# A change to a kernel

A Trainium2 kernel in Tile. Each change is traced through the code before it is run; then its result is given, and at the end why.

## The inputs

From the reference program:

~~~python
D_MODEL = 1024
BATCH = 1
SEQ = 1024
DEPTH = 2
N_A_LAYERS = DEPTH // 2
N_B_LAYERS = DEPTH - N_A_LAYERS
MLSTM_HEADS = 8
MLSTM_QK_DIM = D_MODEL // 2 // MLSTM_HEADS
MLSTM_V_DIM = D_MODEL // MLSTM_HEADS
MLSTM_CHUNK = 64
MLSTM_SPLITS = [MLSTM_HEADS * MLSTM_QK_DIM, MLSTM_HEADS * MLSTM_QK_DIM, MLSTM_HEADS * MLSTM_V_DIM,
                MLSTM_HEADS * MLSTM_V_DIM, MLSTM_HEADS, MLSTM_HEADS]
MLSTM_IN = sum(MLSTM_SPLITS)
FOX_HEADS = 16
FOX_HEAD_DIM = D_MODEL // FOX_HEADS
FOX_BLOCK = 128
D_FF = 2816
CONV_WIDTH = 3
EPS = 1e-6
kernel_name = 'hybrid_mlstm_fox_yoco_trunk'
_drawn_inputs = setup_inputs
def setup_inputs(seed: int = 0) -> dict:
    key = jax.random.key(seed)
    ks = jax.random.split(key, 24)
    D, H = D_MODEL, MLSTM_HEADS
    f32 = jnp.float32
    def nrm(k, shape, scale):
        return jax.random.normal(k, shape, f32) * scale
    def gain(k, shape):
        return 1.0 + 0.05 * jax.random.normal(k, shape, f32)
    x = jax.random.normal(ks[0], (BATCH, SEQ, D), f32)
    norm_mix_pre = gain(ks[1], (DEPTH, D))
    norm_mix_post = gain(ks[2], (DEPTH, D))
    norm_ffn_pre = gain(ks[3], (DEPTH, D))
    norm_ffn_post = gain(ks[4], (DEPTH, D))
    mlstm_w_in = nrm(ks[5], (N_A_LAYERS, D, MLSTM_IN), D ** -0.5)
    mlstm_b_gate = jnp.concatenate([
        nrm(ks[6], (N_A_LAYERS, H), 0.1),
        jax.random.uniform(ks[7], (N_A_LAYERS, H), f32, minval=3.0, maxval=6.0)], axis=-1)
    mlstm_norm = gain(ks[8], (N_A_LAYERS, H * MLSTM_V_DIM))
    mlstm_w_out = nrm(ks[9], (N_A_LAYERS, H * MLSTM_V_DIM, D), (H * MLSTM_V_DIM) ** -0.5)
    kv_norm = gain(ks[10], (D,))
    kv_w = nrm(ks[11], (D, 2 * D + FOX_HEADS), D ** -0.5)
    kv_b_f = jax.random.uniform(ks[12], (FOX_HEADS,), f32, minval=1.0, maxval=6.0)
    fox_w_qg = nrm(ks[13], (N_B_LAYERS, D, 2 * D), D ** -0.5)
    fox_w_out = nrm(ks[14], (N_B_LAYERS, D, D), D ** -0.5)
    ffn_w_up = nrm(ks[15], (DEPTH, D, 2 * D_FF), D ** -0.5)
    ffn_conv_w = nrm(ks[16], (DEPTH, CONV_WIDTH, 2 * D_FF), CONV_WIDTH ** -0.5)
    ffn_conv_b = nrm(ks[17], (DEPTH, 2 * D_FF), 0.02)
    ffn_w_down = nrm(ks[18], (DEPTH, D_FF, D), D_FF ** -0.5)
    return {'x': x, 'norm_mix_pre': norm_mix_pre, 'norm_mix_post': norm_mix_post,
            'norm_ffn_pre': norm_ffn_pre, 'norm_ffn_post': norm_ffn_post,
            'mlstm_w_in': mlstm_w_in, 'mlstm_b_gate': mlstm_b_gate, 'mlstm_norm': mlstm_norm,
            'mlstm_w_out': mlstm_w_out, 'kv_norm': kv_norm, 'kv_w': kv_w, 'kv_b_f': kv_b_f,
            'fox_w_qg': fox_w_qg, 'fox_w_out': fox_w_out, 'ffn_w_up': ffn_w_up,
            'ffn_conv_w': ffn_conv_w, 'ffn_conv_b': ffn_conv_b, 'ffn_w_down': ffn_w_down}
def setup_inputs(seed=0):
    import zlib
    import numpy as np
    out = dict(_drawn_inputs(seed))
    spreads = {}
    factors = {}
    for name, (base, spread) in spreads.items():
        noise = np.random.default_rng([zlib.crc32(name.encode()), seed]).standard_normal(out[name].shape)
        drawn = base * np.exp(spread * noise) if base else spread * noise
        out[name] = __import__('jax').numpy.asarray(drawn.astype(out[name].dtype))
    for name, factor in factors.items():
        out[name] = (out[name] * factor).astype(out[name].dtype)
    return out
~~~

## The kernel

This version passes the check below. Parts that the changes do not touch are left out, as marked.

~~~python
from contextlib import ExitStack
from functools import partial
import concourse.bass as bass
import concourse.tile as tile
from concourse import mybir
from concourse.masks import make_identity
from concourse._compat import with_exitstack
F32 = mybir.dt.float32
F32R = mybir.dt.float32r
BF16 = mybir.dt.bfloat16
I32 = mybir.dt.int32
AF = mybir.ActivationFunctionType
ALU = mybir.AluOpType
AX = mybir.AxisListType
PSUM = bass.MemoryType.PSUM
DRAM = bass.MemoryType.DRAM
P = 128
S = 1024
D = 1024
NT = S // P
ND = D // P
EPS = 1e-6
SEPS = 1e-3
NEG = -1e30
GUESS = float(0x5f3759df - (1 << 31))
NSLOT = 33
HOP = 120.0
PIECES = (8, 20, 26, 32, 38)
QUOTA = [(48, 56, 20, 20)] + [(33, 37, 33, 37)] * 6 + [(24, 24, 24, 24)]
WIDE = {14: 1032, 31: 1032, 0: 1088, 1: 1088, 2: 1088, 3: 1088, 15: 1088, 29: 1088}
class Core:
    def __init__(self, ctx, tc):
        self.tc = tc
        nc = self.nc = tc.nc
        self.arena = ctx.enter_context(tc.tile_pool(name="arena", bufs=1))
        c = self.const = ctx.enter_context(tc.tile_pool(name="const", bufs=1))
        self.dram = ctx.enter_context(tc.tile_pool(name="dram", bufs=1, space=DRAM))
        pp = ctx.enter_context(tc.tile_pool(name="psum", bufs=1, space=PSUM))
        self.ident = c.tile([P, P], F32, name="ident")
        make_identity(nc, self.ident)
        self.identb = c.tile([P, P], BF16, name="identb")
        nc.vector.tensor_copy(self.identb, self.ident)
        self.maskb = c.tile([P, P], BF16, name="maskb")
        nc.gpsimd.memset(self.maskb, 0.0)
        nc.gpsimd.affine_select(out=self.maskb, in_=self.maskb, pattern=[[-1, P]],
                                compare_op=ALU.is_ge, fill=NEG, base=0, channel_multiplier=1)
        self.xh = c.tile([P, ND, S], F32R, name="xh")
        self.xl = c.tile([P, ND, S], F32R, name="xl")
        self.eps = c.tile([P, 1], F32, name="eps")
        nc.gpsimd.memset(self.eps, EPS)
        self.junk = c.tile([P, 512], F32, name="junk")
        self.ring = c.tile([P, 64, 8], F32, name="ring")
        self.nring = 0
        self.slots = {}
        self.two = pp.tile([P, 1024], F32, name="two")
        self.b = [pp.tile([P, 512], F32, name=f"b{i}") for i in range(6)]
        self.count = {}
    def slot(self, i, dt):
        if self.slots.get(i, (None, None))[1] != dt:
            self.slots[i] = self.arena.tile([P, WIDE.get(i, 1024)], dt, tag=f"s{i}", name=f"s{i}"), dt
        return self.slots[i][0]
    def f(self, i, n=1024):
        return self.slot(i, F32)[:, :n]
    def r(self, i, n=1024):
        return self.slot(i, F32R)[:, :n]
    def wide(self, *banks):
        if not banks:
            return [(self.two, 0, 1024)]
        return [(self.b[i], 512 * n, 512 * n + 512) for n, i in enumerate(banks)]
    @staticmethod
    def at(wide, c, n=512):
        for v, lo, hi in wide:
            if lo <= c < hi:
                return v[:, c - lo:c - lo + n]
    def in_order(self):
        return self.tc.manual_schedule(engines={mybir.EngineType.PE})
    def turn(self, key, items):
        n = self.count.get(key, 0)
        self.count[key] = n + 1
        return items[n % len(items)]
    def bank(self, key, banks):
        i = self.turn(key, banks)
        return self.two[:, :512] if i < 0 else self.b[i]
    def stile(self, n):
        self.nring += 1
        return self.ring[:, self.nring % 64, :n]
    def rsqrt(self, v, h, n):
# ... lines 88 to 91 left out
        for _ in range(3):
# ... lines 93 to 98 left out
        return y
    def rms_scale(self, src, root=True):
        nc = self.nc
        ss, h = self.stile(1), self.stile(1)
        if not isinstance(src, list):
            src = [(src, 0, D)]
        for n, (part, a, b) in enumerate(src):
            acc = ss if n == 0 else self.stile(1)
            nc.scalar.activation(self.junk.bitcast(BF16)[:, a:b], part, AF.Square, accum_out=acc)
# ... lines 108 to 121 left out
    def split(self, hi, lo, src):
        self.nc.scalar.copy(hi, src)
        self.nc.vector.tensor_tensor(lo, src, hi, ALU.subtract)
    def transpose_split(self, h, hi, lo, banks):
        for b in range(2):
            tp = self.b[banks[b]].rearrange("p (d t) -> p d t", d=4)
            for d in range(4):
                e = 4 * b + d
                self.nc.tensor.transpose(tp[:, d], h[:, e * P:(e + 1) * P], self.ident)
            self.split(hi[:, 4 * b:4 * b + 4], lo[:, 4 * b:4 * b + 4], tp)
    def tail_a(self, z, y, res, t, gpost, store, root=True):
        nc = self.nc
        rs = self.rms_scale(y, root)
        for part, a, b in y if isinstance(y, list) else [(y, 0, D)]:
            nc.vector.scalar_tensor_tensor(z[:, a:b], part, rs, gpost[:, a:b], ALU.mult, ALU.mult)
        c = 608
        nc.gpsimd.tensor_tensor(res[:, c:], res[:, c:], z[:, c:], ALU.add)
        nc.vector.tensor_tensor(res[:, :c], res[:, :c], z[:, :c], ALU.add)
        nc.sync.dma_start(store[t * P:(t + 1) * P, :], res)
    def tail_b(self, h, z, g, root=True):
        rs = self.rms_scale(z, root)
        if g is None:
            self.nc.scalar.activation(h, z, AF.Copy, scale=rs)
        else:
            self.nc.vector.scalar_tensor_tensor(h, z, rs, g, ALU.mult, ALU.mult)
    def tail_c(self, h, t, banks):
        cols = slice(t * P, (t + 1) * P)
        self.transpose_split(h, self.xh[:, :, cols], self.xl[:, :, cols], banks)
    def bcast_row(self, tile_, row):
        self.nc.sync.dma_start(tile_, row.partition_broadcast(P))
    def load_w(self, w, ranges, gain, his, los, raws, later=None):
        nc = self.nc
        n = sum(b - a for a, b in ranges)
        nd = ND // len(his)
        wh, wl = [], []
        for j, (sh, sl, sr) in enumerate(zip(his, los, raws)):
            raw = self.f(sr, nd * n).rearrange("p (d c) -> p d c", d=nd)
            hi = self.r(sh, nd * n).rearrange("p (d c) -> p d c", d=nd)
            lo = self.r(sl, nd * n).rearrange("p (d c) -> p d c", d=nd)
            o = 0
            for a, b in ranges:
                nc.sync.dma_start(raw[:, :, o:o + b - a],
                                  w[j * nd * P:(j + 1) * nd * P, a:b].rearrange("(d p) c -> p d c", p=P))
                o += b - a
            todo = []
            if gain is not None:
                todo.append(partial(nc.gpsimd.tensor_tensor, raw, raw,
                                    gain[:, j * nd:j * nd + nd].unsqueeze(2).broadcast_to([P, nd, n]), ALU.mult))
            e = nd if later is None else 2
            todo += [partial(self.split, hi[:, i:i + e], lo[:, i:i + e], raw[:, i:i + e]) for i in range(0, nd, e)]
            if later is None:
                for do in todo:
                    do()
            else:
                later += todo
            wh += [hi[:, d] for d in range(nd)]
            wl += [lo[:, d] for d in range(nd)]
        return wh, wl
    def load_rows(self, w, d, gain, sh, sl, sr):
        nc = self.nc
        hi, lo, raw = self.r(sh), self.r(sl), self.f(sr)
        nc.sync.dma_start(raw, w[d * P:(d + 1) * P, :])
        if gain is None:
            self.split(hi, lo, raw)
        else:
            g = gain[:, d:d + 1]
            nc.scalar.activation(hi, raw, AF.Copy, scale=g)
            nc.vector.scalar_tensor_tensor(lo, raw, g, hi, ALU.mult, ALU.subtract)
        return hi, lo
    def acc(self, out, terms):
        n = len(terms)
        for i, (st, mv) in enumerate(terms):
            self.nc.tensor.matmul(out, st, mv, start=i == 0, stop=i == n - 1)
    def proj_T(self, ps, w, c, n=512):
        wh, wl = w
        cs = slice(c, c + n)
        self.acc(ps, [(st[d], mv[:, d, cs]) for d in range(ND)
                      for st, mv in ((wh, self.xh), (wh, self.xl), (wl, self.xh))])
    def proj(self, ps, t, w):
        wh, wl = w
        cols = slice(t * P, (t + 1) * P)
        self.acc(ps, [(st[:, d, cols], mv[d]) for d in range(ND)
                      for st, mv in ((self.xh, wh), (self.xh, wl), (self.xl, wh))])
    def out_steps(self, ps, t, w, k0, k1):
        cols = slice(t * P, (t + 1) * P)
        for kk in range(k0, k1):
            wh, wl = w[kk]
            sh, sl = self.xh[:, kk, cols], self.xl[:, kk, cols]
            for st, mv in ((sh, wh), (sh, wl), (sl, wh)):
                for c in (0, 512):
                    self.nc.tensor.matmul(self.at(ps, c), st, mv[:, c:c + 512],
                                          start=kk == 0 and st is sh and mv is wh, stop=kk == 7 and st is sl)
                yield
    def out_proj(self, ps, t, w, k0=0, k1=8):
        for _ in self.out_steps(ps, t, w, k0, k1):
            pass
    def log_sigmoid(self, z, n, tmp):
# ... lines 219 to 229 left out
        nc.vector.scalar_tensor_tensor(q, q, 1.0, s, ALU.add, ALU.mult)
        nc.vector.tensor_scalar(z, z, 0.0, None, ALU.min)
        nc.vector.scalar_tensor_tensor(z, q, -2.0, z, ALU.mult, ALU.add)
def conv_params(k, conv_w, conv_b, name, slot, i):
    nc = k.nc
    n = conv_b.shape[0] // P
    cp = k.const.tile([P, 4, n], F32, name=name)
    cr = k.f(slot, 512).rearrange("p (j c) -> p j c", j=4)[:n]
    nc.sync.dma_start(cr[:, 0:3], conv_w.rearrange("j (f p) -> f j p", p=P))
    nc.sync.dma_start(cr[:, 3], conv_b.rearrange("(f p) -> f p", p=P))
    ps = k.b[i][:, :4 * n].rearrange("p (j n) -> p j n", j=4)
    for j in range(4):
        nc.tensor.transpose(ps[:, j], cr[:, j], k.ident[:n, :n])
    nc.vector.tensor_copy(cp, ps)
    return cp
def mlstm(k, x, gpre, w_in, b_gate, hnorm, w_out, gpost, gnext, scr, x1, params, follow):
    nc = k.nc
    H = 8
# ... lines 248 to 255 left out
    k.bcast_row(bgb, b_gate)
    def v_tile(gi, t, w, n=256):
        ps = k.bank(*nat)[:, :n]
        k.proj(ps, t, w)
        s, j = k.turn("ve", [(s, j) for j in range(3) for s in (6, 7)])
        ve = k.f(s)[:, j * 258:(j + 1) * 258].rearrange("p (h e) -> p h e", h=2)
        nc.gpsimd.memset(ve[:, :, 128:129], 1.0)
        nc.scalar.copy(ve[:, :, 0:128], ps[:, 0:256].rearrange("p (h e) -> p h e", h=2))
        nc.sync.dma_start(scr["v"][t * P:(t + 1) * P, 2 * gi:2 * gi + 2, :], ve)
        if gi == 0:
            nc.vector.tensor_tensor(Gi[:, t], ps[:, 256:264], bgb[:, 0:8], ALU.add)
            nc.vector.tensor_tensor(Gf[:, t], ps[:, 264:272], bgb[:, 8:16], ALU.add)
    def v_weights(gi, his, los, raws):
        r = [(1024 + gi * 256, 1280 + gi * 256)]
        if gi == 0:
            r.append((3072, 3088))
        return k.load_w(w_in, r, None, his, los, raws)
    def o_tile(gi, t, w, *ring):
        ps = k.bank(*ring)[:, :256]
        k.proj(ps, t, w)
        j = k.turn("so", range(4))
        so = k.f(24)[:, j * 256:(j + 1) * 256]
        nc.scalar.activation(so, ps, AF.Tanh, scale=0.5)
        nc.gpsimd.tensor_scalar(so, so, 0.5, 0.5, ALU.mult, ALU.add)
        nc.sync.dma_start(scr["so"][t * P:(t + 1) * P, gi * 256:(gi + 1) * 256], so)
    def o_weights(gi, his, los, raws):
        return k.load_w(w_in, [(2048 + gi * 256, 2304 + gi * 256)], None, his, los, raws)
    def rows_of(src, slot, *banks):
        ps = k.wide(*banks)
        for t in range(NT):
            nc.tensor.transpose(k.at(ps, t * P, P)[:H], src[:, t, :], k.ident)
        r = k.f(slot)[:H]
        for part, a, b in ps:
            nc.vector.tensor_copy(r[:, a:b], part[:H])
        return r
    def chunked(r):
        return r.rearrange("h (c t) -> h c t", t=P)
# ... lines 293 to 341 left out
    gcols = k.const.tile([P, 3, NT, H], F32, name="gcols")
    cols = k.b[0][:, :3 * NT * H].rearrange("p (j c h) -> p j c h", j=3, c=NT)
# ... lines 344 to 347 left out
    decb = k.const.tile([P, 4, NT], F32, name="decb")
# ... lines 349 to 351 left out
    hn = k.const.tile([P, ND], F32, name="hn")
    nc.sync.dma_start(hn, hnorm.rearrange("(d p) -> p d", p=P))
    for gi, his, los, raws in ((2, (12, 13), (17, 18), (14, 16)), (3, (0, 1), (2, 3), (15, 29))):
# ... lines 355 to 358 left out
        sh, sl, sr = ((8, 10, 4), (9, 11, 5), (12, 17, 14), (13, 18, 16))[p]
# ... lines 360 to 377 left out
        sh, sl, sr = ((0, 2, 15), (1, 3, 29), (8, 10, 4), (9, 11, 5))[p]
# ... lines 379 to 391 left out
    def four(a):
        return a.rearrange("p (r t) -> p r t", r=4)
# ... lines 394 to 398 left out
        qk, qn = k.f((19, 20)[e]), k.f((21, 22)[e])
# ... lines 400 to 418 left out
    def scores(c, o):
        for j in range(2):
            sp = four(k.b[j])
            rows = slice(j * 64, (j + 1) * 64)
            for p in range(4):
                nc.tensor.matmul(sp[:, p], o["kc"][rows, p], o["qc"][rows, p], start=True, stop=True)
            nc.vector.tensor_tensor(pm[:, j], sp, o["rb"][:, j], ALU.mult)
    def update(c, o, ps):
# ... lines 427 to 431 left out
        for p in ps:
            U = k.b[p % 2]
# ... lines 434 to 475 left out
    def gate(c):
        nc.sync.dma_start(so, scr["so"][c * P:(c + 1) * P])
    def heads(c, num, rs):
        for p in range(4):
            for j in range(2):
                hd = 2 * p + j
                nc.vector.scalar_tensor_tensor(hs[:, hd * P:(hd + 1) * P], num[p, j][:, 0:128],
                                               rs[:, hd:hd + 1], so[:, hd * P:(hd + 1) * P], ALU.mult, ALU.mult)
        if 0 < c < NT - 1:
            gate(c + 1)
    def turn_heads(c):
        k.tail_c(hs, c, (2, 3))
    def turn_next(c):
        k.tail_c(k.f(28), c, (0, 1))
    w = []
    def out_weights(*slots):
        for ss in slots:
            w.append(k.load_rows(w_out, len(w), hn, *ss))
    def res_of(c):
        return k.f((24, 27)[c % 2])
    def project(c, between, cut=7):
        y = k.wide() if c < NT - 1 else k.wide(4, 5)
        nc.sync.dma_start(res_of(c), x[c * P:(c + 1) * P, :])
        k.out_proj(y, c, w, 0, cut)
        between()
        k.out_proj(y, c, w, cut, 8)
        k.tail_a(k.f(28), y, res_of(c), c, k.f(32), x1, False)
        k.tail_b(k.f(28), res_of(c), k.f(30), False)
# ... lines 504 to 514 left out
    def o2(*ts):
        for t in ts:
            o_tile(2, t, ow[2], "nat2", (-1, 5))
    def o3(*ts):
        for t in ts:
            o_tile(3, t, ow[3], "nat3", (-1,))
# ... lines 521 to 527 left out
        nd = numerators(0, cur)
# ... lines 529 to 536 left out
        nd = numerators(1, nxt)
# ... lines 538 to 549 left out
            def between():
                turn_heads(i)
                turn_next(i - 2)
# ... lines 553 to 557 left out
        for _ in range(12):
            next(follow)
        project(NT - 1, lambda: turn_next(NT - 2), 8)
        for _ in range(84):
            next(follow)
        turn_next(NT - 1)
def ffn(k, m, w_up, cps, layer, w_down, gpost, src, dst, follow):
    nc = k.nc
    NF = 22
    G = 2
    LAST = 4
    cp = cps[layer]
    seen = [0] * NT
    def yacc(t):
        return k.f(m["Y"][t])
    def cv():
        return k.f(k.turn("cv", m["C"]))
    def weights(f, part):
        col = part * NF + f
        sh, sl = m["W"][(2 * f + part) % 3]
        return k.load_w(w_up, [(col * P, (col + 1) * P)], None, (sh,), (sl,), (k.turn("raw", m["R"]),))
    us = [k.wide(2, 3), k.wide(4, 5)]
    def up(part, w, c, n):
        wh, wl = w
        cs = slice(c, c + n)
        for d in range(ND):
            for i, (st, mv) in enumerate(((wh, k.xh), (wh, k.xl), (wl, k.xh))):
                nc.tensor.matmul(k.at(us[part], c, n), st[d], mv[:, d, cs], start=d == 0 and i == 0 and c % 512 == 0,
                                 stop=d == ND - 1 and i == 2 and c + n in (512, S))
                yield
    def conv(f, part):
        col = part * NF + f
        u = us[part]
        y = cv()
        for v, a, b in u:
            nc.scalar.activation(y[:, a:b], v, AF.Identity, bias=cp[:, 3, col:col + 1], scale=cp[:, 2, col:col + 1])
        for j in (1, 2):
            for v, a, b in u:
                e = min(b + j, S)
                nc.vector.scalar_tensor_tensor(y[:, a + j:e], v[:, :e - a - j], cp[:, 2 - j, col:col + 1], y[:, a + j:e],
                                               ALU.mult, ALU.add)
        return y
    def wdown(f):
        sh, sl = m["W"][(2 * NF - 3 + f - (NF - 2)) % 3] if f >= NF - 2 else k.turn("wd", (m["D"][0:2], m["D"][2:4]))
        return k.load_rows(w_down, f, None, sh, sl, k.turn("raw", m["R"]))
    def act(f):
        return m["W"][(2 * NF - 1) % 3] if f == NF - 1 else k.turn("at", (m["A"][0:2], m["A"][2:4], m["A"][4:6]))
    def down(items, t, part=None, ps=None):
        cs = slice(t * P, (t + 1) * P)
        ps = ps or k.wide(*k.turn("y", ((), (0, 1))))
        for n, (ah, al, wh, wl) in enumerate(items):
# ... lines 609 to 627 left out
    for f in range(NF):
# ... lines 629 to 638 left out
        nc.vector.tensor_tensor(y, g, y, ALU.mult)
        sh, sl = act(f)
        ah, al = k.r(sh), k.r(sl)
        k.split(ah, al, y)
        if prev is not None:
            for t in range(NT):
                down(prev, t)
            prev = None
        cur.append((ah, al, *wdown(f)))
        if len(cur) == G and f < NF - LAST:
            prev, cur = cur, []
    gpb = k.f(m["G"])
    k.bcast_row(gpb, gpost)
    def finish(t):
        res = k.f(m["C"][t % 3])
        nc.sync.dma_start(res, src[t * P:(t + 1) * P, :])
        k.tail_a(yacc(t), yacc(t), res, t, gpb, dst)
        if follow is not None:
            k.tail_b(yacc(t), res, None)
    def turn(t):
        k.tail_c(yacc(t), t, (2, 3))
    with k.in_order():
        early = [down(cur, t, False) for t in range(2)]
        for t in range(NT):
            if t < 2:
                down(cur, t, True, early[t])
            else:
                down(cur, t)
            finish(t)
            if follow is not None and t >= 3:
                turn(t - 3)
            if follow is not None and t == 6:
                next(follow)
        if follow is not None:
            for x in (0, -5, 0, -6, 0, 0, -7):
                if x:
                    turn(-x)
                else:
                    next(follow)
def fox(k, kv_w, kv_b, w_qg, w_out, kv_norm, gpre, gpost, gnext, scr, src, dst, follow):
    nc, tc = k.nc, k.tc
    H = 16
    gains = k.const.tile([P, 2, ND], F32, name="gains")
    nc.sync.dma_start(gains[:, 0], kv_norm.rearrange("(d p) -> p d", p=P))
    nc.sync.dma_start(gains[:, 1], gpre.rearrange("(d p) -> p d", p=P))
    bfb = k.const.tile([P, H], F32, name="bfb")
    k.bcast_row(bfb, kv_b)
    F = k.const.tile([P, NT, H], F32, name="F")
    def v_weights(gi, his, los, raws):
        r = [(1024 + gi * 256, 1280 + gi * 256)]
        if gi == 0:
            r.append((2048, 2064))
        return k.load_w(kv_w, r, gains[:, 0], his, los, raws)
    def v_tile(gi, t, w, banks):
        n = 256 if gi else 272
        ps = k.bank("fnat%d" % len(banks), banks)[:, :n]
        k.proj(ps, t, w)
        s, j = k.turn("fve", ((28, 0), (30, 0), (28, 1), (30, 1)))
        vf = k.r(s)[:, j * 512:(j + 1) * 512]
        ve = vf.rearrange("p (a b e) -> p a b e", a=2, b=4)
        pv = ps[:, 0:256].rearrange("p (a b e) -> p a b e", a=2, b=2)
        nc.scalar.copy(ve[:, :, 0:4:3], pv)
        nc.vector.tensor_tensor(ve[:, :, 1:3], pv, ve[:, :, 0:4:3], ALU.subtract)
        nc.sync.dma_start(scr["v"][t * P:(t + 1) * P, gi * 512:(gi + 1) * 512], vf.bitcast(F32))
        if gi == 0:
            nc.vector.tensor_tensor(F[:, t], ps[:, 256:272], bfb, ALU.add)
    def v_group(gi, his, los, raws, banks, rows=()):
        w = v_weights(gi, his, los, raws)
        for t in range(NT):
            v_tile(gi, t, w, banks)
            if t % 2 and rows:
                rows.pop(0)()
    first_sets = ((4, 5), (8, 9))
    def weights(w_, col, gain, later=None):
        sh, sl = k.turn("pw", first_sets + ((8, 9), (10, 11)) * 11)
        return k.load_w(w_, [(col, col + P)], gain, (sh,), (sl,), (k.turn("pr", (6, 7)),), later)
    def proj(job, w):
        wh, wl = w
        outs = None
        for c in (0, 512):
            ps = k.bank("pj", (4, 5))
            cs = slice(c, c + 512)
            for d in range(ND):
                for i, (st, mv) in enumerate(((wh, k.xh), (wh, k.xl), (wl, k.xh))):
                    nc.tensor.matmul(ps, st[d], mv[:, d, cs], start=d == 0 and i == 0, stop=d == ND - 1 and i == 2)
                    if d == ND - 1 and i == 2:
                        outs = job(c, ps, outs)
                    yield
    def job_qk(p, dh, dl, scale):
        def done(c, ps, outs):
            if outs is None:
                sh, sl = k.turn("qk", ((17, 18), (12, 13)))
                outs = k.r(sh), k.r(sl)
            th, tl = outs
            cs = slice(c, c + 512)
            if scale is None:
                k.split(th[:, cs], tl[:, cs], ps)
            else:
                nc.scalar.activation(th[:, cs], ps, AF.Copy, scale=scale)
                nc.vector.scalar_tensor_tensor(tl[:, cs], ps, scale, th[:, cs], ALU.mult, ALU.subtract)
            if c:
                nc.sync.dma_start(dh[p * P:(p + 1) * P, :], th.bitcast(F32))
                nc.sync.dma_start(dl[p * P:(p + 1) * P, :], tl.bitcast(F32))
            return outs
        return done
    def gate():
        return k.f(32)
    def job_g(p):
        def done(c, ps, outs):
            cs = slice(c, c + 512)
            sg = gate()
            nc.scalar.activation(sg[:, cs], ps, AF.Tanh, scale=0.5)
            nc.gpsimd.tensor_scalar(sg[:, cs], sg[:, cs], 0.5, 0.5, ALU.mult, ALU.add)
        return done
    def of_k(p):
        return job_qk(p, scr["kh"], scr["kl"], None), kv_w, p * P, gains[:, 0]
    def of_q(p):
        return job_qk(p, scr["qh"], scr["ql"], 0.125), w_qg, p * P, gains[:, 1]
    def of_g(p):
        return job_g(p), w_qg, D + p * P, gains[:, 1]
    def steps(jobs):
        ahead = None
        for n, (job, w_, col, gain) in enumerate(jobs):
            w = ahead or weights(w_, col, gain)
            later = []
            ahead = weights(*jobs[n + 1][1:], later) if n + 1 < len(jobs) else None
            for i, _ in enumerate(proj(job, w)):
                if later and i in PIECES:
                    later.pop(0)()
                yield
    w0 = v_weights(0, (0, 1), (2, 3), (15, 29))
    yield
    for t in range(NT):
        v_tile(0, t, w0, (4, 5))
        yield
    v_group(1, (10, 11), (12, 13), (8, 9), (0, 1, -1))
    k.log_sigmoid(F.rearrange("p t h -> p (t h)"), NT * H, k.f(19))
    cps = k.wide(0, 1)
    for t in range(NT):
        nc.tensor.transpose(k.at(cps, t * P, P)[:H], F[:, t, :], k.ident)
    lf, ones, cR = k.f(20)[:H], k.f(21)[:H], k.f(22)[:H]
    for part, a, b in cps:
        nc.vector.tensor_copy(lf[:, a:b], part[:H])
    nc.gpsimd.memset(ones, 1.0)
    nc.vector.tensor_tensor_scan(cR, ones, lf, 0.0, ALU.mult, ALU.add)
    cref = k.stile(NT)[:H]
    nc.vector.tensor_copy(cref, cR.rearrange("h (c t) -> h c t", t=P)[:, :, 0])
    def bias_row(r):
        s = k.turn("be", ((23, 25, 26), (24, 27, 32)))
        e, eh, el = k.f(s[0])[:H], k.r(s[1])[:H], k.r(s[2])[:H]
        nc.vector.tensor_scalar(e, cR, -1.0, cref[:, r:r + 1], ALU.mult, ALU.add)
        k.split(eh, el, e)
        nc.sync.dma_start(scr["kb"][:, r, :], eh.bitcast(F32))
        nc.sync.dma_start(scr["kb"][:, 8 + r, :], el.bitcast(F32))
    oh = k.f(31)[:NT]
    nc.gpsimd.memset(oh, 1.0)
    nc.gpsimd.affine_select(out=oh.rearrange("r (a t) -> r a t", a=NT), in_=oh.rearrange("r (a t) -> r a t", a=NT),
                            pattern=[[1, NT], [0, P]], compare_op=ALU.is_equal, fill=0.0, base=0, channel_multiplier=-1)
    ohr = k.r(32)[:NT]
    nc.vector.tensor_copy(ohr, oh)
    for j in range(2):
        nc.sync.dma_start(scr["oh"][8 * j:8 * j + 8, :], ohr.bitcast(F32))
    rows = [partial(bias_row, r) for r in range(NT)]
    for _ in steps([of_k(0), of_q(0)]):
        pass
    v_group(2, (14, 16), (0, 1), (15, 29), (2, 3, -1), rows)
    v_group(3, (10, 11), (2, 3), (6, 7), (2, 3, -1), rows)
    def load(h):
        s = ((0, 1, 15, 29, 14), (2, 3, 4, 5, 16))[h % 2]
        K1, K2, Q1, Q2, V = k.r(s[0]), k.r(s[1])[:80], k.r(s[2]), k.r(s[3])[:80], k.r(s[4])
        r = slice(h * 64, (h + 1) * 64)
        for dst_, a, b in ((K1[0:64], scr["kh"][r], None), (K1[64:128], scr["kh"][r], None), (K2[0:64], scr["kl"][r], None),
                           (K2[64:80], scr["kb"][h], None), (Q1[0:64], scr["qh"][r], None), (Q1[64:128], scr["ql"][r], None),
                           (Q2[0:64], scr["qh"][r], None), (Q2[64:80], scr["oh"], None)):
            nc.sync.dma_start(dst_.bitcast(F32), a)
        nc.sync.dma_start(V.bitcast(F32).rearrange("p (j e) -> p j e", j=NT),
                          scr["v"][:, h * P:(h + 1) * P].rearrange("(j s) e -> s j e", s=P))
        return K1, K2, Q1, Q2, V.rearrange("p (j e) -> p j e", j=NT)
    pts = {}
    def scores(h, g, i4):
        K1, K2, Q1, Q2, _ = loaded[h]
        i = 4 * g + i4
        n = (i + 1) * P
        qs = slice(i * P, (i + 1) * P)
        ps = k.two if g else k.b[0]
        for a, (st, mv) in enumerate(((Q1, K1), (Q2, K2))):
            for c in range(0, n, 512):
                e = min(n, c + 512)
                nc.tensor.matmul(ps[:, c:e], st[:, qs], mv[:, c:e], start=a == 0, stop=a == 1 and e < n)
        nc.tensor.matmul(ps[:, n - P:n], k.identb, k.maskb, start=False, stop=True)
        nm, dn, rd = k.stile(1), k.stile(1), k.stile(1)
        nc.vector.tensor_reduce(nm, ps[:, :n], AX.X, ALU.max, negate=True)
        pt = k.f(19 + i4) if g else k.f(23 + i4 // 2)[:, (i4 % 2) * 512:(i4 % 2) * 512 + 512]
        nc.scalar.activation(pt[:, :n], ps[:, :n], AF.Exp, bias=nm, accum_out=dn)
        nc.vector.reciprocal(rd, dn)
        nc.gpsimd.tensor_scalar(pt[:, :n], pt[:, :n], rd, 1.0, ALU.mult, ALU.mult)
        pts[g, i4] = pt
    def spread(g, j):
        i0 = max(j - 4 * g, 0)
        tp = k.bank("T", (2, 3))
        for i in range(i0, 4):
            nc.tensor.transpose(tp[:, i * P:(i + 1) * P], pts[g, i][:, j * P:(j + 1) * P], k.ident)
        tt = k.r(k.turn("PT", (25, 26, 27, 28)))
        th, tl = tt[:, :512], tt[:, 512:]
        k.split(th[:, i0 * P:], tl[:, i0 * P:], tp[:, i0 * P:])
        return th[:, i0 * P:], tl[:, i0 * P:]
    def values(h, g, j, t2):
        O = k.b[1]
        n = 4 * g + 4
        i0 = max(j - 4 * g, 0)
        for a, m in enumerate(t2):
            nc.tensor.matmul(O[:, i0 * P:], loaded[h][4][:, j], m, start=j == 0 and a == 0, stop=j == n - 1 and a == 1)
        if j == n - 1:
            odd = h % 2
            hi = slice(64 * odd, 64 * odd + 64)
            lo = slice(64 - 64 * odd, 128 - 64 * odd)
            gs = slice(g * 512, (g + 1) * 512)
            nc.scalar.copy(k.junk[hi], O[lo])
            nc.vector.tensor_tensor(out_of(h // 2)[hi, gs], O[hi], k.junk[hi], ALU.add)
    def out_of(p):
        return k.f((30, 31)[p % 2])
    def finish(p, g=None):
        oP, sg = out_of(p), gate()
        if p < 7:
            nc.gpsimd.tensor_tensor(oP, oP, sg, ALU.mult)
            nc.sync.dma_start(scr["o"][:, p, :], oP)
        else:
            gs = slice(g * 512, (g + 1) * 512)
            nc.gpsimd.tensor_tensor(oP[:, gs], oP[:, gs], sg[:, gs], ALU.mult)
            k.split(k.xh[:, 7, gs], k.xl[:, 7, gs], oP[:, gs])
    w = []
    def out_weights(*slots):
        for ss in slots:
            w.append(k.load_rows(w_out, len(w), None, *ss, k.turn("pr", (6, 7))))
    def gather(t):
        cs = slice(t * P, (t + 1) * P)
        ot = k.f((29, 14)[t % 2], 896).rearrange("p (q t) -> p q t", t=P)
        nc.sync.dma_start(ot, scr["o"][:, :, cs])
        k.split(k.xh[:, 0:7, cs], k.xl[:, 0:7, cs], ot)
    def y_of(t):
        return k.wide(*((4, 5), ())[t % 2])
    def closing():
        out_weights((12, 13), (17, 18), (8, 9), (10, 11))
        gather(0)
        for n in range(4):
            yield from k.out_steps(y_of(0), 0, w, n, n + 1)
    COL = 1 / 2.4
    jobs = []
    for p in range(8):
        jobs += ([of_k(p + 1), of_q(p + 1)] if p < 7 else []) + ([of_g(p - 1)] if p else [])
    jobs.append(of_g(7))
    fill = steps(jobs)
    NFILL = 48 * len(jobs)
    close = closing()
    loaded = {0: load(0), 1: load(1)}
    now, budget, filled, done = 0.0, 0, 0, 0
    busy = {"dve": 0.0, "act": 0.0, "pool": 0.0}
    free = [0.0, 0.0]
    tfree = [0.0, 0.0]
    ofree = 0.0
    pready = {}
    su, vu, tj, vj = [0, 0], 0, 0, 0
    spreads = {}
    def use(eng, ready, ns):
        busy[eng] = max(busy[eng], ready + HOP) + ns
        return busy[eng]
    def filler():
        nonlocal filled, budget, now
        next(fill)
        filled += 1
        budget -= 1
        now += 512 * COL
        if filled % 24 == 0:
            use("dve", use("act", now, 500), 600)
        if filled % 48 - 1 in PIECES[1:]:
            use("dve", use("act", now, 300), 330)
    with k.in_order():
        while vu < 32 or filled < NFILL:
            c = []
            for g in range(2):
                h, i = divmod(su[g], 4)
                if h in loaded and (vu > 2 * h + g - 2 or vu == 2 * h + g - 2 and tj > 4 * g + i):
                    c.append((free[g], 3 + h + h + g))
            if su[vu % 2] >= 4 * (vu // 2) + 4:
                nj = 4 * (vu % 2) + 4
                if vj < tj:
                    r = spreads[vj][1]
                    c.append((max(r, ofree) if vj == 0 else r, 1))
                if tj < nj and tj - vj < 3:
                    c.append((max(pready[vu], tfree[tj % 2]), 2))
            ready = [x for x in c if x[0] <= now]
            g_next = min(144 * done + 336, 1008) if done < 7 else NFILL
            if not ready and (budget > 0 or not c) and filled < min(NFILL, g_next + 23):
                filler()
            elif not ready and filled == NFILL and min(su) >= 60 and next(close, 1) is None:
                now += 2 * 512 * COL
            else:
                r, kind = min(ready, key=lambda x: x[1]) if ready else min(c)
                now = max(now, r)
                if kind > 2:
                    h, g = divmod(kind - 3, 2)
                    si = su[g] % 4
                    if si == 0:
                        budget += QUOTA[h // 2][2 * (h % 2) + g]
                    scores(h, g, si)
                    n = (4 * g + si + 1) * P
                    now += 2 * n * COL + 53
                    free[g] = use("act", use("dve", now, 60 + n * 1.04), 280 + n * 0.84) + HOP
                    pready[2 * h + g] = use("pool", use("dve", free[g], 80), 60 + n * 1.2) + HOP
                    su[g] += 1
                elif kind == 1:
                    h, g = divmod(vu, 2)
                    w_ = 512 - max(vj - 4 * g, 0) * P
                    values(h, g, vj, spreads[vj][0])
                    now += 2 * w_ * COL
                    vj += 1
                    if vj == nj:
                        ofree = use("dve", use("act", now, 500), 600) + HOP
                        vu, tj, vj = vu + 1, 0, 0
                else:
                    h, g = divmod(vu, 2)
                    w_ = 512 - max(tj - 4 * g, 0) * P
                    t2 = spread(g, tj)
                    now += 2 * w_ * COL
                    hi_ = use("act", now, 60 + 0.84 * w_) + HOP
                    lo_ = use("dve", hi_, 70 + 1.04 * w_) + HOP
                    spreads[tj] = (t2, max(hi_, lo_ - w_ * COL))
                    tfree[tj % 2] = lo_
                    tj += 1
            for h in range(2, 16):
                if h not in loaded and vu > 2 * (h - 2) + 1 and (h % 2 or filled >= 144 * (h // 2) - (48 if h == 2 else 96)):
                    loaded[h] = load(h)
            while done < 7 and vu > 4 * done + 3 and filled >= min(144 * done + 240, 1008):
                finish(done)
                done += 1
        for g in range(2):
            finish(7, g)
        for _ in close:
            pass
        gather(1)
        out_weights((0, 1), (2, 3), (4, 5), (15, 16))
        gpb, gnb = k.f(23), k.f(24)
        k.bcast_row(gpb, gpost)
        k.bcast_row(gnb, gnext)
        k.out_proj(y_of(0), 0, w, 4, 7)
        k.out_proj(y_of(1), 1, w, 0, 7)
        def z_of(t):
            return k.f((21, 22)[t % 2])
        def turn(t):
            k.tail_c(z_of(t), t, (0, 1))
        for t in range(NT):
            res = k.f((19, 20)[t % 2])
            nc.sync.dma_start(res, src[t * P:(t + 1) * P])
            y = y_of(t)
            if t > 2:
                k.out_proj(y, t, w, 0, 4)
                turn(t - 2)
                k.out_proj(y, t, w, 4, 8)
            elif t == 2:
                k.out_proj(y, t, w)
                turn(0)
            else:
                k.out_proj(y, t, w, 7, 8)
            if t + 2 < NT:
                gather(t + 2)
            k.tail_a(z_of(t), y, res, t, gpb, dst)
            k.tail_b(z_of(t), res, gnb)
        next(follow)
        for _ in range(12):
            next(follow)
        turn(6)
        for _ in range(84):
            next(follow)
        turn(7)
@with_exitstack
def hybrid_trunk_kernel(ctx: ExitStack, tc: tile.TileContext, x, norm_mix_pre, norm_mix_post, norm_ffn_pre,
                        norm_ffn_post, mlstm_w_in, mlstm_b_gate, mlstm_norm, mlstm_w_out, kv_norm, kv_w, kv_b_f,
                        fox_w_qg, fox_w_out, ffn_w_up, ffn_conv_w, ffn_conv_b, ffn_w_down, out):
    k = Core(ctx, tc)
# ... lines 1018 to 1020 left out
    def scratch(name, shape, dt=F32):
        return k.dram.tile(shape, dt, name=name)
# ... lines 1023 to 1025 left out
    ms = {"v": scratch("m_v", [S, 8, 129]), "so": scratch("m_so", [S, D]), "q": scratch("m_q", [4, P, S]),
          "qi": scratch("m_qi", [4, P, S]), "k": scratch("m_k", [4, P, S]), "kn": scratch("m_kn", [S, 4, P]),
          "R": scratch("m_R", [8, S]), "wi": scratch("m_wi", [8, S]), "dec": scratch("m_dec", [8, NT])}
    fs = {"v": scratch("f_v", [S, 16 * P]), "kh": scratch("f_kh", [D, S]), "kl": scratch("f_kl", [D, S]),
          "qh": scratch("f_qh", [D, S]), "ql": scratch("f_ql", [D, S]), "kb": scratch("f_kb", [16, 16, S]),
          "oh": scratch("f_oh", [16, S]), "o": scratch("f_o", [P, 7, S])}
    cps = []
    def params():
        for i in range(2):
            cps.append(conv_params(k, ffn_conv_w[i], ffn_conv_b[i], f"cp{i}", 21 + i, i))
    def finish(*streams):
        for g in streams:
            for _ in g:
                pass
# ... lines 1040 to 1050 left out
_INS = ['x', 'norm_mix_pre', 'norm_mix_post', 'norm_ffn_pre', 'norm_ffn_post', 'mlstm_w_in', 'mlstm_b_gate',
        'mlstm_norm', 'mlstm_w_out', 'kv_norm', 'kv_w', 'kv_b_f', 'fox_w_qg', 'fox_w_out', 'ffn_w_up',
        'ffn_conv_w', 'ffn_conv_b', 'ffn_w_down']
_OUTS = [((1, 1024, 1024), 'float32')]
def kernel(**inputs):
# ... lines 1056 to 1062 left out
    for name in _INS:
        a = _np.ascontiguousarray(inputs[name])
        arrays[f"in_{name}_dram"] = a
        args.append(nc.dram_tensor(f"in_{name}_dram", a.shape, _mybir.dt.from_np(a.dtype), kind="ExternalInput").ap())
    for i, (shape, dtype) in enumerate(_OUTS):
        dt = _mybir.dt.from_np(_np.dtype(dtype))
        args.append(nc.dram_tensor(f"out_{i}_dram", shape, dt, kind="ExternalOutput").ap())
# ... lines 1070 to 1075 left out
~~~

## The check

Each version is built for the chip and then run in the instruction-level simulator with its race detector on. The run must end, and the outputs must be finite and agree with the reference within bounds. A version can fail by a data race, a semaphore race, a deadlock, NaN or inf, wrong values, a read of memory that it has not written, or a refusal by the build. The simulator fills memory that was never written with NaN and refuses most reads of bytes that still belong to an earlier tile. Tile gives a tile its slot at its first write; tiles of one tag take their slots in the order in which the code first writes them, while other ready work may be reordered; a deadlock over slots is found when the kernel is built. The race detector takes semaphore waits and drains, with what follows from them, as order. Queue order serves between TensorE's matmuls and transposes, except in the row-tile case below; on another engine it does not order a compute instruction's write after an earlier compute instruction's read, whatever the distance. It also counts as data races, when nothing orders them, two engines on one PSUM bank and 32-partition quadrant, reads included; two matmuls from different row tiles of one tiling mode into one bank and quadrant; and two Pool instructions in which different Q7 cores both read or both write the same 16 partitions, the cores being counted from each operand's start partition. A wait on an engine's compute instruction covers its earlier compute instructions. Most reads of SBUF or PSUM bytes last written under another tensor's name are refused, padding included.

## Change 1, to the kernel above

~~~diff
--- before.py
+++ after.py
@@ -25,8 +25,9 @@
 GUESS = float(0x5f3759df - (1 << 31))
 NSLOT = 33
 HOP = 120.0
-PIECES = (8, 20, 26, 32, 38)
-QUOTA = [(48, 56, 20, 20)] + [(33, 37, 33, 37)] * 6 + [(24, 24, 24, 24)]
+PIECES = {5: (8, 20, 26, 32, 38), 10: (6, 8, 17, 21, 25, 29, 33, 37, 41, 45)}
+QUOTA = [(24, 26, 24, 26)] + [(35, 38, 35, 38)] * 6 + [(38, 38, 38, 38)]
+HURRY = True
 WIDE = {14: 1032, 31: 1032, 0: 1088, 1: 1088, 2: 1088, 3: 1088, 15: 1088, 29: 1088}
 class Core:
     def __init__(self, ctx, tc):
@@ -153,7 +154,7 @@
         nc = self.nc
         n = sum(b - a for a, b in ranges)
         nd = ND // len(his)
-        wh, wl = [], []
+        wh, wl, first, todo = [], [], [], []
         for j, (sh, sl, sr) in enumerate(zip(his, los, raws)):
             raw = self.f(sr, nd * n).rearrange("p (d c) -> p d c", d=nd)
             hi = self.r(sh, nd * n).rearrange("p (d c) -> p d c", d=nd)
@@ -163,19 +164,19 @@
                 nc.sync.dma_start(raw[:, :, o:o + b - a],
                                   w[j * nd * P:(j + 1) * nd * P, a:b].rearrange("(d p) c -> p d c", p=P))
                 o += b - a
-            todo = []
             if gain is not None:
-                todo.append(partial(nc.gpsimd.tensor_tensor, raw, raw,
+                first.append(partial(nc.gpsimd.tensor_tensor, raw, raw,
                                     gain[:, j * nd:j * nd + nd].unsqueeze(2).broadcast_to([P, nd, n]), ALU.mult))
-            e = nd if later is None else 2
+            e = nd if later is None else 256 // n
             todo += [partial(self.split, hi[:, i:i + e], lo[:, i:i + e], raw[:, i:i + e]) for i in range(0, nd, e)]
             if later is None:
-                for do in todo:
+                for do in first + todo:
                     do()
-            else:
-                later += todo
+                first, todo = [], []
             wh += [hi[:, d] for d in range(nd)]
             wl += [lo[:, d] for d in range(nd)]
+        if later is not None:
+            later += first + todo
         return wh, wl
     def load_rows(self, w, d, gain, sh, sl, sr):
         nc = self.nc
@@ -684,16 +685,18 @@
     bfb = k.const.tile([P, H], F32, name="bfb")
     k.bcast_row(bfb, kv_b)
     F = k.const.tile([P, NT, H], F32, name="F")
-    def v_weights(gi, his, los, raws):
+    def v_weights(gi, his, los, raws, later=None):
         r = [(1024 + gi * 256, 1280 + gi * 256)]
         if gi == 0:
             r.append((2048, 2064))
-        return k.load_w(kv_w, r, gains[:, 0], his, los, raws)
+        return k.load_w(kv_w, r, gains[:, 0], his, los, raws, later)
     def v_tile(gi, t, w, banks):
         n = 256 if gi else 272
         ps = k.bank("fnat%d" % len(banks), banks)[:, :n]
         k.proj(ps, t, w)
-        s, j = k.turn("fve", ((28, 0), (30, 0), (28, 1), (30, 1)))
+        v_split(gi, t, ps, k.turn("fve", (28, 30)))
+    def v_split(gi, t, ps, s):
+        j = k.turn("fvh%d" % s, (0, 1))
         vf = k.r(s)[:, j * 512:(j + 1) * 512]
         ve = vf.rearrange("p (a b e) -> p a b e", a=2, b=4)
         pv = ps[:, 0:256].rearrange("p (a b e) -> p a b e", a=2, b=2)
@@ -708,9 +711,10 @@
             v_tile(gi, t, w, banks)
             if t % 2 and rows:
                 rows.pop(0)()
-    first_sets = ((4, 5), (8, 9))
+    def next_set():
+        return k.turn("pw", ((4, 5), (8, 9)) + ((8, 9), (10, 11), (12, 13)) * 8)
     def weights(w_, col, gain, later=None):
-        sh, sl = k.turn("pw", first_sets + ((8, 9), (10, 11)) * 11)
+        sh, sl = next_set()
         return k.load_w(w_, [(col, col + P)], gain, (sh,), (sl,), (k.turn("pr", (6, 7)),), later)
     def proj(job, w):
         wh, wl = w
@@ -724,11 +728,25 @@
                     if d == ND - 1 and i == 2:
                         outs = job(c, ps, outs)
                     yield
+    def v_ahead(gi, later=None):
+        (h0, l0), (h1, l1) = next_set(), next_set()
+        return v_weights(gi, (h0, h1), (l0, l1), (6, 7), later)
+    def v_steps(gi, w):
+        wh, wl = w
+        for t in range(NT):
+            ps = k.bank("pj", (4, 5))[:, :256]
+            cols = slice(t * P, (t + 1) * P)
+            for d in range(ND):
+                for i, (st, mv) in enumerate(((k.xh, wh), (k.xh, wl), (k.xl, wh))):
+                    nc.tensor.matmul(ps, st[:, d, cols], mv[d], start=d == 0 and i == 0, stop=d == ND - 1 and i == 2)
+                    if d == ND - 1 and i == 2:
+                        v_split(gi, t, ps, k.turn("fvs", (17, 18)))
+                    if (3 * d + i) % 2:
+                        yield
     def job_qk(p, dh, dl, scale):
         def done(c, ps, outs):
             if outs is None:
-                sh, sl = k.turn("qk", ((17, 18), (12, 13)))
-                outs = k.r(sh), k.r(sl)
+                outs = k.r(17), k.r(18)
             th, tl = outs
             cs = slice(c, c + 512)
             if scale is None:
@@ -750,22 +768,28 @@
             nc.scalar.activation(sg[:, cs], ps, AF.Tanh, scale=0.5)
             nc.gpsimd.tensor_scalar(sg[:, cs], sg[:, cs], 0.5, 0.5, ALU.mult, ALU.add)
         return done
+    def of(kind, p, job, w_, col, gain):
+        return (kind, p), partial(weights, w_, col, gain), partial(proj, job)
     def of_k(p):
-        return job_qk(p, scr["kh"], scr["kl"], None), kv_w, p * P, gains[:, 0]
+        return of("k", p, job_qk(p, scr["kh"], scr["kl"], None), kv_w, p * P, gains[:, 0])
     def of_q(p):
-        return job_qk(p, scr["qh"], scr["ql"], 0.125), w_qg, p * P, gains[:, 1]
+        return of("q", p, job_qk(p, scr["qh"], scr["ql"], 0.125), w_qg, p * P, gains[:, 1])
     def of_g(p):
-        return job_g(p), w_qg, D + p * P, gains[:, 1]
+        return of("g", p, job_g(p), w_qg, D + p * P, gains[:, 1])
+    def of_v(gi):
+        return ("v", gi), partial(v_ahead, gi), partial(v_steps, gi)
     def steps(jobs):
         ahead = None
-        for n, (job, w_, col, gain) in enumerate(jobs):
-            w = ahead or weights(w_, col, gain)
+        for n, (name, load_, run) in enumerate(jobs):
+            w = ahead or load_()
             later = []
-            ahead = weights(*jobs[n + 1][1:], later) if n + 1 < len(jobs) else None
-            for i, _ in enumerate(proj(job, w)):
-                if later and i in PIECES:
+            ahead = jobs[n + 1][1](later) if n + 1 < len(jobs) else None
+            places = PIECES[len(later)] if later else ()
+            for i, _ in enumerate(run(w)):
+                piece = i in places
+                if piece:
                     later.pop(0)()
-                yield
+                yield name, i + 1, piece
     w0 = v_weights(0, (0, 1), (2, 3), (15, 29))
     yield
     for t in range(NT):
@@ -802,7 +826,6 @@
     for _ in steps([of_k(0), of_q(0)]):
         pass
     v_group(2, (14, 16), (0, 1), (15, 29), (2, 3, -1), rows)
-    v_group(3, (10, 11), (2, 3), (6, 7), (2, 3, -1), rows)
     def load(h):
         s = ((0, 1, 15, 29, 14), (2, 3, 4, 5, 16))[h % 2]
         K1, K2, Q1, Q2, V = k.r(s[0]), k.r(s[1])[:80], k.r(s[2]), k.r(s[3])[:80], k.r(s[4])
@@ -878,20 +901,21 @@
     def y_of(t):
         return k.wide(*((4, 5), ())[t % 2])
     def closing():
-        out_weights((12, 13), (17, 18), (8, 9), (10, 11))
+        out_weights((12, 13), (17, 18), (8, 9), (10, 11), (0, 1))
         gather(0)
-        for n in range(4):
+        for n in range(5):
             yield from k.out_steps(y_of(0), 0, w, n, n + 1)
     COL = 1 / 2.4
     jobs = []
     for p in range(8):
-        jobs += ([of_k(p + 1), of_q(p + 1)] if p < 7 else []) + ([of_g(p - 1)] if p else [])
+        jobs += ([of_v(3)] if p == 5 else []) + ([of_k(p + 1), of_q(p + 1)] if p < 7 else []) + ([of_g(p - 1)] if p else [])
     jobs.append(of_g(7))
+    ends = [name for name, _, _ in jobs]
     fill = steps(jobs)
-    NFILL = 48 * len(jobs)
     close = closing()
     loaded = {0: load(0), 1: load(1)}
-    now, budget, filled, done = 0.0, 0, 0, 0
+    now, budget, done = 0.0, 0, 0
+    gone = {}
     busy = {"dve": 0.0, "act": 0.0, "pool": 0.0}
     free = [0.0, 0.0]
     tfree = [0.0, 0.0]
@@ -899,21 +923,36 @@
     pready = {}
     su, vu, tj, vj = [0, 0], 0, 0, 0
     spreads = {}
+    def size(name):
+        return 96 if name[0] == "v" else 48
+    def over(kind, p):
+        return gone.get((kind, p), 0) == size((kind, p))
     def use(eng, ready, ns):
         busy[eng] = max(busy[eng], ready + HOP) + ns
         return busy[eng]
     def filler():
-        nonlocal filled, budget, now
-        next(fill)
-        filled += 1
+        nonlocal budget, now
+        name, n, piece = next(fill)
+        gone[name] = n
+        if n == size(name):
+            ends.pop(0)
         budget -= 1
         now += 512 * COL
-        if filled % 24 == 0:
+        if name[0] == "v":
+            if n % 12 == 0:
+                use("dve", use("act", now, 270), 330)
+        elif n % 24 == 0:
             use("dve", use("act", now, 500), 600)
-        if filled % 48 - 1 in PIECES[1:]:
+        if piece:
             use("dve", use("act", now, 300), 330)
+    def may_fill():
+        if not ends:
+            return False
+        kind, p = ends[0]
+        return kind != "g" or done >= p or gone.get(ends[0], 0) < 23
+    after_fill = False
     with k.in_order():
-        while vu < 32 or filled < NFILL:
+        while vu < 32 or ends:
             c = []
             for g in range(2):
                 h, i = divmod(su[g], 4)
@@ -921,18 +960,21 @@
                     c.append((free[g], 3 + h + h + g))
             if su[vu % 2] >= 4 * (vu // 2) + 4:
                 nj = 4 * (vu % 2) + 4
-                if vj < tj:
+                if vj < tj and (vj < nj - 1 or done >= vu // 4 - 1):
                     r = spreads[vj][1]
                     c.append((max(r, ofree) if vj == 0 else r, 1))
                 if tj < nj and tj - vj < 3:
                     c.append((max(pready[vu], tfree[tj % 2]), 2))
             ready = [x for x in c if x[0] <= now]
-            g_next = min(144 * done + 336, 1008) if done < 7 else NFILL
-            if not ready and (budget > 0 or not c) and filled < min(NFILL, g_next + 23):
+            hurry = not after_fill and len(loaded) < 16 and vu >= 2 * len(loaded) - 4 and not over("q", len(loaded) // 2)
+            hurry = HURRY and hurry and may_fill()
+            if hurry or not ready and (budget > 0 or not c) and may_fill():
                 filler()
-            elif not ready and filled == NFILL and min(su) >= 60 and next(close, 1) is None:
+                after_fill = True
+            elif not ready and not ends and min(su) >= 60 and next(close, 1) is None:
                 now += 2 * 512 * COL
             else:
+                after_fill = False
                 r, kind = min(ready, key=lambda x: x[1]) if ready else min(c)
                 now = max(now, r)
                 if kind > 2:
@@ -966,9 +1008,9 @@
                     tfree[tj % 2] = lo_
                     tj += 1
             for h in range(2, 16):
-                if h not in loaded and vu > 2 * (h - 2) + 1 and (h % 2 or filled >= 144 * (h // 2) - (48 if h == 2 else 96)):
+                if h not in loaded and vu > 2 * (h - 2) + 1 and over("k", h // 2) and over("q", h // 2) and (h < 12 or over("v", 3)):
                     loaded[h] = load(h)
-            while done < 7 and vu > 4 * done + 3 and filled >= min(144 * done + 240, 1008):
+            while done < 7 and vu > 4 * done + 3 and over("g", done):
                 finish(done)
                 done += 1
         for g in range(2):
@@ -976,11 +1018,11 @@
         for _ in close:
             pass
         gather(1)
-        out_weights((0, 1), (2, 3), (4, 5), (15, 16))
+        out_weights((2, 3), (4, 5), (15, 16))
         gpb, gnb = k.f(23), k.f(24)
         k.bcast_row(gpb, gpost)
         k.bcast_row(gnb, gnext)
-        k.out_proj(y_of(0), 0, w, 4, 7)
+        k.out_proj(y_of(0), 0, w, 5, 7)
         k.out_proj(y_of(1), 1, w, 0, 7)
         def z_of(t):
             return k.f((21, 22)[t % 2])
~~~

### Trace

1. The hunks in order.
 - `PIECES` becomes a dict keyed by piece count; `QUOTA` changes; `HURRY` is added.
 - `load_w` collects `first` and `todo` across halves, with split width `256 // n`.
 - `v_weights` takes `later`; `v_tile` hands its evacuation to `v_split` (slots 28, 30).
 - `next_set` rotates slots 4,5 / 8,9 and then 8..13 under key "pw".
 - `v_ahead` and `v_steps` are new: raws in slots 6,7, PSUM banks 4,5, results in slots 17,18.
 - `job_qk` always uses slots 17,18.
 - Jobs become (name, load, run) triples; `steps` yields a triple.
 - `v_group(3, (10, 11), (2, 3), (6, 7), (2, 3, -1), rows)` is deleted.
 - `closing` takes a fifth weight row in slots 0,1.
 - The fill scheduler counts by name (`gone`, `ends`), with new gates for `values`, `load`, `finish`.
 - The tail loads three weight rows and starts at kk 5.

2. `load_w` piece counts. For n = 128, nd = 8, e = 2: four splits and one gain make 5. For `v_ahead`, n = 256, nd = 4, e = 1: four splits per half and two gains make 10. `PIECES[10]` has ten places, the last 45, below the 48 steps of the preceding g3 job. All pieces are therefore issued before `v_steps` starts. With `later` None, each half runs `first + todo` and both lists are reset, so nothing is issued twice. Closed.

3. Slots in "pw". k0 takes (4,5) and q0 (8,9). The fill then gives k1 (8,9), q1 (10,11), k2 (12,13), q2 (8,9), g0 (10,11), and so on to q5 (8,9), g3 (10,11), v3 (12,13) and (8,9), k6 (10,11), q6 (12,13), ending with g7 (12,13). That is 2 + 24 turns, equal to the list's 26 entries. Could a set be overwritten while its job runs? Each preload goes to a set different from the running job's; v3's two sets avoid g3's (10,11), and k6's (10,11) avoids v3's. The removed qk use of 12,13 leaves those slots free for weights. Closed by the order of the list.

4. Raws 6,7 for v3. g3's raw was consumed by pieces popped during q5, so the v3 loads, issued as g3 begins, follow those reads in program order and Tile supplies the wait. k6's raw is loaded when v3 begins, after v3's ten pieces. No conflict here.

5. `v_steps`: 8 tiles with 24 matmuls each, yielding when `(3 * d + i) % 2`, gives 12 per tile and 96 in all, as `size` says. The last matmul has index 23, odd, so `gone` reaches 96. Each tile has one accumulation group in its bank with `start` on the first matmul; the Trainium skill's PSUM page says that start clears that bank's bits, and no other open group shares it. The reads of `ps` by ScalarE and VectorE are in `v_split`, and the next use of that bank is two tiles later, with Tile's dependency between. Output halves alternate by `k.turn("fvh%d" % s, (0, 1))`. Legal operands.

6. Scheduler: can `c` be empty with no filler allowed? g_p stops after 23 steps until `done >= p`, which needs `finish(p-1)`, hence heads 2p-2 and 2p-1 and g_{p-1}; their k and q jobs precede g_p in `jobs`. The held last `values` of pair q needs `finish(q-2)`, whose g job may fill because `done` is already q-2. Heads 12 to 15 wait for v3, which precedes k6. At the end, g7 needs done = 7, hence vu of at least 28 and g6. No circular wait appears.

7. The gate at 23 also guards slot 32: the first half of g_p is written at the 24th step, after `finish(p-1)` has been issued. Good.

8. `closing` with (0,1): these hold K1 and K2 of even heads. It starts when `min(su) >= 60`, that is, after head 14's scores in both groups, so the last readers of 0 and 1 are already issued. Five rows early and three late make eight, and `out_proj(y_of(0), 0, w, 5, 7)` continues from kk 5. `gather(0)` needs pairs 0..6, and an empty `ends` implies done = 7. Closed.

9. The deleted `v_group(3, ...)` call. Its V columns are rewritten by `of_v(3)`, and `load(h)` waits for `over("v", 3)` when h is at least 12. But the call also carried `rows`. What does `rows` do? `rows = [partial(bias_row, r) for r in range(NT)]` holds eight calls, and `v_group` runs one only at `if t % 2 and rows: rows.pop(0)()`. Over t = 0..7 that is t = 1, 3, 5, 7: four calls.

10. Before the change, group 2 popped r = 0..3 and group 3 popped r = 4..7. Afterwards only `v_group(2, ..., rows)` remains, so `bias_row(4)` to `bias_row(7)` are never called. Does another place drain `rows`? `v_steps` calls `v_split` and does not touch `rows`; neither do `steps`, `closing` nor the scheduler. All of this part of `fox` is printed.

11. Consequence. `bias_row(r)` is the only writer of `scr["kb"][:, r, :]` and `scr["kb"][:, 8 + r, :]`. The scratch is `scratch("f_kb", [16, 16, S])`. Rows 4..7 and 12..15 of every head stay unwritten. `load(0)`, before the fill loop, does `nc.sync.dma_start(K2[64:80], scr["kb"][h])` through its list, reading all 16 rows. So the first load already reads 8 × 1024 fp32 never written.

12. Could the one-hot rows hide it? Q2[64:80] holds `scr["oh"]`, zero for unselected blocks, but the contraction multiplies zero by the NaN fill, which gives NaN in the scores from i = 0 on. Even with finite contents, query blocks 4..7 would get no right bias. Nothing masks the fault on any schedule.

13. Ranking: steps 2 to 8 found no other fault. The missing rows are certain and are met first at `load(0)`, as a DMA read of unwritten DRAM scratch; NaN in the scores is the downstream effect. The forecast is failure by a read of memory that was never written, with NaN as the alternative form of the report.

Verdict before the run: it reads memory that it has not written, or goes out of bounds (chance of passing: 3 in 100).

### Result

The version produced NaN or inf.

~~~text
NonfiniteError: f_kb_108 has 8192 nan elements, 50%
~~~

## Trying a fix

Steps 9 to 11 found this. The 8192 nan elements in f_kb_108 are eight unwritten rows times 1024, 50% of the 16 rows that one `load` fetches. All eight `bias_row` calls must be issued before `load(0)`; group 2 can pop one after each tile.

~~~diff
--- before.py
+++ after.py
@@ -710,5 +710,5 @@
         for t in range(NT):
             v_tile(gi, t, w, banks)
-            if t % 2 and rows:
+            if rows:
                 rows.pop(0)()
     def next_set():
~~~

Group 2 now pops r = 0..7 over its eight tiles, so all 16 rows of each head are written before `load(0)`. Group 1 has an empty `rows` and is unchanged. The rotating slots 23 to 27 and 32 are reused sooner, which Tile orders. The remaining risk is a fault in the new fill scheduler, `of_v(3)` or the early `closing` that the NaN read hid; the slot rotation and gates recount cleanly. Chance of passing: 87 in 100.

The patched version passed the check.

The run confirms the missing `bias_row` calls and shows that the scheduler, `of_v(3)` and `closing` hide no second fault that the check sees; the patched version was not run on a chip. The patch cures the fault and adds no order. It keeps all of the change and gives up the spacing of one `bias_row` per two tiles in group 2. No hunk was tested alone.

## Why change 1 failed

The deciding rule is the check's: never-written memory is filled with NaN, and most reads of it fail the version, as this one does. Here the report names the scratch tensor that was read. The read is likely that of `load(0)`, the first in the code to read `scr["kb"]`; the message names the tensor and not the instruction. Before the change, the second `v_group` call with `rows` issued the other four entries ahead of that load.

A chip would likely give wrong values too (not run): the rows would hold whatever DRAM had.

The trace in hindsight. Step 9 decided the case by asking what else the deleted call carried and by counting its pops; step 10 holds, since no other printed place drains `rows`. Step 13 ranked the unwritten read first and NaN as the alternative form of the report; the report took the NaN form. Step 12's NaN in the scores was not seen, since the report stops at the scratch tensor.

To carry over. When a call is deleted and its main work moved elsewhere, check every argument it also drained, here `rows`, and count the remaining pops against the list's length before the first read of what those entries write.
